# A change to a kernel

A Trainium2 kernel in raw Bass. Each change is traced through the code before it is run; then its result is given, and at the end why.

## The inputs

From the reference program:

~~~python
D_MODEL = 1024
BATCH = 1
SEQ = 256
DEPTH = 2
CTX_LEN = 256
GRID_W = 64
NORM_EPS = 1e-6
N_BRANCHES = 3
GLA_HEADS = 4
GLA_DK = D_MODEL // (2 * GLA_HEADS)
GLA_DV = D_MODEL // GLA_HEADS
GLA_QK = GLA_HEADS * GLA_DK
GLA_V = GLA_HEADS * GLA_DV
GLA_RANK = 16
GLA_TEMP = 16.0
GLA_CHUNK = 64
HEAD_DIM = 128
ATT_Q_HEADS = D_MODEL // HEAD_DIM
ATT_KV_HEADS = ATT_Q_HEADS // 4
ATT_GROUP = ATT_Q_HEADS // ATT_KV_HEADS
ATT_Q = ATT_Q_HEADS * HEAD_DIM
ATT_KV = ATT_KV_HEADS * HEAD_DIM
ROPE_THETA = 10000.0
Q_BLOCK = 128
LRU_WIDTH = D_MODEL
LRU_BLOCKS = 8
LRU_BW = LRU_WIDTH // LRU_BLOCKS
LRU_C = 8.0
LRU_CONV = 4
LRU_CONV_LEFT = 2
D_FF = 2816
FFN_CONV = 3
FFN_CONV_LEFT = 1
IN_SPLITS = (GLA_QK, GLA_QK, GLA_V, GLA_V, GLA_RANK, GLA_RANK,
             ATT_Q, ATT_KV, ATT_KV, LRU_WIDTH, LRU_WIDTH, N_BRANCHES * D_MODEL)
D_IN = 2 * GLA_QK + 2 * GLA_V + 2 * GLA_RANK + ATT_Q + 2 * ATT_KV + 2 * LRU_WIDTH + N_BRANCHES * D_MODEL
~~~

The reference program's inputs, by name, type and shape:

~~~text
x: float32 [1, 256, 1024]
c: float32 [1, 1024]
ctx: float32 [1, 256, 1024]
c_ctx: float32 [1024]
w_ada: float32 [2, 1024, 6144]
b_ada: float32 [2, 6144]
norm_gains: float32 [2, 4, 1024]
w_in: float32 [2, 1024, 9760]
gla_w_decay: float32 [2, 2, 16, 512]
gla_b_decay: float32 [2, 2, 512]
gla_norm_g: float32 [2, 1024]
att_q_norm_g: float32 [2, 128]
att_k_norm_g: float32 [2, 128]
lru_conv_w: float32 [2, 4, 1024]
lru_conv_b: float32 [2, 1024]
lru_w_gates: float32 [2, 2, 2, 8, 128, 128]
lru_b_gates: float32 [2, 2, 2, 1024]
lru_lambda: float32 [2, 2, 1024]
w_branch: float32 [2, 3, 1024, 1024]
w_out: float32 [2, 1024, 1024]
ffn_w_up: float32 [2, 1024, 5632]
ffn_conv_w: float32 [2, 3, 5632]
ffn_conv_b: float32 [2, 5632]
ffn_w_down: float32 [2, 2816, 1024]
~~~

## The kernel

This version passes the check below. Parts that the changes do not touch are left out, as marked.

~~~python
from contextlib import ExitStack
import numpy as np
import concourse.bass as bass
from concourse import mybir
F32 = mybir.dt.float32
F32R = mybir.dt.float32r
I32 = mybir.dt.int32
ALU = mybir.AluOpType
ACT = mybir.ActivationFunctionType
AX_X = mybir.AxisListType.X
P = 128
D_MODEL, SEQ, CTX, DEPTH, GRID_W = 1024, 256, 256, 2, 64
TOK = CTX + SEQ
KT = D_MODEL // P
EPS = 1e-6
HEADS, DK, DV, RANK, TEMP, CHUNK = 4, 128, 256, 16, 16.0, 64
NCH = TOK // CHUNK
AQ, AKV, HD = 8, 2, 128
BLOCKS = 8
D_FF = 2816
FT = D_FF // P
UK, UC = 4, 256
RAW, HI, LEAD = 7, 3, 2
# ... lines 24 to 35 left out
AK, AC = 2, 512
ADA_SUM = KT // AK
ADA_CHUNKS = DEPTH * 6 * D_MODEL // AC
# ... lines 39 to 48 left out
UNIT, PAIR_UNIT, LAST_UNIT, PAIR_AT = [], {}, {}, {}
for _l in range(DEPTH):
    for _n, _i in PAIR_ORDER:
        PAIR_AT[_l, _n, _i] = len(PAIR_AT)
# ... lines 53 to 59 left out
for _u, (_, _, _, _, _q) in enumerate(UNIT):
    PAIR_UNIT.setdefault(_q, _u)
    LAST_UNIT[_q] = _u
# ... lines 63 to 69 left out
RING, RING_W, RING_A = [], {}, {}
# ... lines 71 to 80 left out
class Chain:
    def __init__(self, eng, sem):
        self.eng, self.sem, self.k = eng, sem, 0
    def link(self, ins):
        ins.then_inc(self.sem, 1)
        self.k += 1
        self.eng.wait_ge(self.sem, self.k)
def build(nc, xt, cvec, weights, w_ada, w_gate, w_lr, w_dec, params, rope, out):
    with ExitStack() as ctx:
        def sb(name, shape, dt=F32):
            return ctx.enter_context(nc.sbuf_tensor(name, shape, dt))
        def sem(name):
            return ctx.enter_context(nc.semaphore(name))
        ident = sb("ident", [P, P])
        ones = sb("ones", [P, P])
        swap = sb("swap", [P, P])
        cs = sb("cs", [P, 2, SEQ])
        scanmask = sb("scanmask", [P, NCH, CHUNK])
# ... lines 99 to 104 left out
        mod = sb("mod", [P, DEPTH, 6 * KT, 2])
        gmod = sb("gmod", [P, DEPTH, 4, KT, 2])
        hbias = sb("hbias", [P, 32])
        sp = sb("sp", [P, 3, 16])
        wdec = sb("wdec", [2 * LRP, HEADS * DK])
# ... lines 110 to 115 stand in the diff
        rsum = sb("rsum", [P, 4, 2])
        SLOT = 4 * TOK
        base = -(-nc.sbuf_base // 64) * 64
        slots = (nc.sbuf_usable_end - base) // SLOT
        ctx.enter_context(nc.sbuf_tensor("arena", [P, slots * TOK], F32, align_bytes=64))
        def at(name, slot, shape, dt=F32, extra=0):
            size = 4 * int(np.prod(shape[1:]))
            assert slot * SLOT + extra + size <= slots * SLOT, (name, slot, size, slots)
            return nc.alloc_sbuf_tensor_at(name, shape, dt, offset=base + slot * SLOT + extra)
        def tiles(name, slot, n, dt=F32):
            return at(name, slot, [P, n, TOK], dt)
        X, H, WR, WH, M = 0, 8, 24, 24 + 2 * RAW, 24 + 2 * RAW + 2 * HI
# ... lines 128 to 141 left out
        gv = at("gv", M + 8, [P, TOK // P, HEADS * DV])
# ... lines 143 to 145 left out
        state = at("state", M + 25, [P, 2, NCH, DV])
        gl_ke, gl_c, gl_ki, gl_ep, gl_qd = (tiles(n, M + 33 + 2 * i, 2)
                                            for i, n in enumerate(("gl_ke", "gl_c", "gl_ki", "gl_ep", "gl_qd")))
        keT = at("keT", M + 43, [P, 2, TOK // P, P])
# ... lines 150 to 156 stand in the diff
        xc = tiles("xc", M + 36, BLOCKS)
        asq = [tiles(f"asq{i}", M + 44 + i, 1) for i in range(2)]
        arot = [at(f"arot{i}", s_, [P, 2, SEQ]) for i, s_ in enumerate((M + 46, M + 49))]
        astat = [tiles(f"astat{i}", M + 47 + i, 1) for i in range(2)]
# ... lines 161 to 168 left out
        sums_of = {n: [[tiles(f"{n}_{what}{i}", s_, 2) for what, s_ in zip(("squares", "scaled_squares", "cross"), v[i])]
# ... lines 170 to 175 left out
        ps = ctx.enter_context(nc.psum_tensor("ps", [P, 8, 512], F32))
        PAIR = [ps[:, 0:2], ps[:, 2:4]]
        KEEP = keep[:].bitcast(I32)
# ... lines 179 to 187 left out
        s_red, s_ada = sem("ada_columns_done"), sem("ada_columns_taken")
# ... lines 189 to 191 left out
        s_sqp, s_xy, s_acc = sem("scaled_squares_made"), sem("cross_made"), sem("sums_added")
        s_cs, s_bs, s_S = sem("scaled_squares_summed"), sem("cross_summed"), sem("next_sum_made")
        s_ym, s_gain = sem("branch_scaled"), sem("gains_made")
        s_nt, s_hhi, s_hf, s_h = sem("scaled_made"), sem("h_hi_made"), sem("h_full_made"), sem("h_made")
# ... lines 196 to 202 left out
        s_keT, s_keTc, s_att, s_attm = sem("keT_done"), sem("keT_copied"), sem("gla_att_done"), sem("gla_att_masked")
        s_kv, s_state, s_o = sem("kv_done"), sem("states_made"), sem("gla_o_done")
        s_ostat, s_oT, s_orstd, s_on = sem("o_rows_scaled"), sem("o_transposed"), sem("o_rstd"), sem("o_normed")
# ... lines 206 to 212 left out
        s_ahi, s_alo = sem("att_hi"), sem("att_lo")
        s_lz, s_ltz, s_lt = sem("lru_logits_done"), sem("lru_logits_taken"), sem("lru_exps_made")
        s_lin, s_ls, s_lh = sem("lru_inputs_made"), sem("lru_sqrt_made"), sem("lru_h_made")
# ... lines 216 to 221 stand in the diff
            a, b = PCOLS[name]
            return par[:, l, a:b]
        def c0_of(l):
            return 0 if l < DEPTH - 1 else CTX
# ... lines 226 to 238 left out
        def wait_pair_used(eng, q):
            eng.wait_ge(s_used, LAST_UNIT[q] + 1)
# ... lines 241 to 254 left out
        def _(sp_):
# ... lines 256 to 275 left out
            for k in range(0, KT, 2):
                sp_.wait_ge(s_x, KT * (2 * DEPTH - 1) + k + 2)
                sp_.dma_start(out[:, k:k + 2], x[:, k:k + 2, CTX:TOK]).then_inc(s_out, 16)
# ... lines 279 to 282 left out
        def _(pool):
# ... lines 284 to 337 left out
        def _(act):
            chain = Chain(act, s_c_act)
            link = chain.link
            A_ = nc.scalar.activation
            def hi(u):
                wait_raw(act, RING_W[u])
                if u >= HI:
                    act.wait_ge(s_used, u - HI + 1)
                A_(whi[u % HI][:], wraw[RING_W[u] % RAW][:], ACT.Copy).then_inc(s_hi, 1)
# ... lines 347 to 360 left out
            def branch(l, name, i, f):
                dst, norm = (mixed, 1) if name == "out" else (y2, 3)
# ... lines 363 to 367 left out
            def evac_first(q):
                l, name, i, _, _ = UNIT[PAIR_UNIT[q]]
                c0, pair_, done = c0_of(l), PAIR[q % 2], taken[q % 2]
# ... lines 371 to 373 left out
                if name == "gqk":
                    A_(gqk[:, i, 0, c0:], pair_[:, 0, c0:], ACT.Copy)
                    A_(gqk[:, i, 1, :], pair_[:, 1, :], ACT.Copy).then_inc(done, 1)
                elif name == "gv":
                    A_(gv[:, :, DV * i:DV * (i + 1)], pair_.rearrange("p a (b c) -> p (a b) c", c=256), ACT.Copy)\
                        .then_inc(done, 1)
                elif name == "akv" and i == 0:
                    A_(ak[:], pair_, ACT.Copy).then_inc(done, 1)
                elif name == "akv":
                    A_(av[:], pair_.rearrange("p a (b c) -> p (a b) c", c=256), ACT.Copy).then_inc(done, 1)
                elif name == "aq":
                    A_(aq[:, 2 * i:2 * i + 2, c0:], pair_[:, :, c0:], ACT.Copy).then_inc(done, 1)
# ... lines 386 to 391 left out
                elif name == "r":
                    A_(pair_[:, :, c0:], pair_[:, :, c0:], ACT.Silu).then_inc(s_rs, 1)
                elif name == "y":
                    ev_free(l, name, i)
                    A_(ev[:, :, c0:], pair_[:, :, c0:], ACT.Gelu_apprx_tanh).then_inc(done, 1)
                elif name in ("g0", "g1", "g2"):
                    ev_free(l, name, i)
                    A_(ev[:, :, c0:], pair_[:, :, c0:], ACT.Tanh, scale=0.5).then_inc(done, 1)
                elif name in ("out", "down"):
                    m = 2 * l + (name == "down")
                    squares, scaled_squares, _ = sums_of[name][min(i, 1)]
# ... lines 403 to 405 left out
                    if i == 2:
                        act.wait_ge(s_acc, 2 * m + 1)
                    A_(squares[:, :, c0:], pair_[:, :, c0:], ACT.Square).then_inc(done, 1)
                    if m < 2 * DEPTH - 1:
                        act.wait_ge(s_yt, 4 * m + i + 1)
                        A_(scaled_squares[:, :, c0:], (mixed if name == "out" else y2)[:, 2 * i:2 * i + 2, c0:], ACT.Square)                            .then_inc(s_sqp, 1)
# ... lines 412 to 420 left out
            def evac_second(q):
                l, name, i, _, _ = UNIT[PAIR_UNIT[q]]
# ... lines 423 to 435 left out
            def edge(u):
                q = UNIT[u - 1][4] if u and LAST_UNIT[UNIT[u - 1][4]] == u - 1 else -1
                if q >= 0:
                    evac_first(q)
                if u + LEAD < NU and u + LEAD not in LATE:
                    hi(u + LEAD)
                if q >= 0:
                    evac_second(q)
            def root(dst, src, done):
                link(A_(dst, src, ACT.Ln, scale=1.0 / D_MODEL, bias=eps[:]))
                A_(dst, dst, ACT.Exp, scale=-0.5).then_inc(done, 1)
            def make_h(l, n, src, c0):
                shift, gain, u0 = (3, 2, first_unit(l, "up")) if n % 2 else (0, 0, first_unit(l, "gqk"))
                for k in range(KT):
                    act.wait_ge(s_gain, 4 * l + gain + 1) if n else act.wait_ge(s_c_gain, 1 + k // UK)
                    act.wait_ge(s_nt, KT * n + k + 1)
                    for dst, done in ((hh, s_hhi), (src, s_hf)):
                        for s in segs_of(c0):
                            c = slice(s * CTX, (s + 1) * CTX)
# ... lines 455 to 462 stand in the diff
                squares, scaled_squares, _ = sums_of[name][2]
                branches = (mixed if name == "out" else y2)[:, 6:8, c0:]
# ... lines 465 to 475 stand in the diff
                branch(l, name, 3, 1).then_inc(taken[q % 2], 1)
                if not last:
                    wait_pair_taken(act, l, name, 3)
                    A_(scaled_squares[:, 1, c0:], branches[:, 1], ACT.Square).then_inc(s_sqp, 1)
# ... lines 480 to 491 left out
            for l in range(DEPTH):
# ... lines 493 to 498 left out
                if l == 0:
                    for j in range(4):
                        act.wait_ge(s_in[j], 16)
                        A_(sq[:, 2 * j:2 * j + 2], x[:, 2 * j:2 * j + 2], ACT.Square).then_inc(s_sq, 1)
# ... lines 503 to 512 left out
                u0 = first_unit(l, "gqk")
# ... lines 514 to 522 left out
                def decay_exps(h):
# ... lines 524 to 526 left out
                    A_(gl_ki[:], gl_c[:], ACT.Exp, scale=-1.0 / TEMP).then_inc(s_ge, 1)
# ... lines 528 to 532 left out
                def out_squares(h):
# ... lines 534 to 539 left out
                    A_(gstat[:, 1, t_first:], gstat[:, 1, t_first:], ACT.Exp, scale=-0.5).then_inc(s_orstd, 1)
# ... lines 541 to 560 left out
                def tile_square(t):
                    n = A_TILES * l + t
                    if t >= AKV:
                        wait_pair_taken(act, l, "aq", (t - AKV) // 2)
                    else:
                        wait_pair_taken(act, l, "akv", 0)
                    act.wait_ge(s_asd, n - 1) if n > 1 else None
                    A_(asq[n % 2][:, 0, att_from(l, t):], att_tile(t)[:, att_from(l, t):], ACT.Square).then_inc(s_asq, 1)
                def tile_rstd(t, bank):
# ... lines 570 to 572 left out
                    A_(astat[n % 2][:, 0, c:], ps[:, bank, c:], ACT.Ln, scale=1.0 / HD, bias=eps[:]).then_inc(s_aln, 1)
# ... lines 574 to 592 left out
                ua = first_unit(l, "aq", 1)
# ... lines 594 to 601 left out
                ub = ua + 2
                for h in range(AQ):
                    even, v = h % 2 == 0, ub + (5 * h + 1) // 2
                    first = (2 if l == 0 else 1) * h
                    for k in ((first, first + 1) if l == 0 else (first,)):
                        probT_copy(k)
# ... lines 608 to 627 stand in the diff
                        edge(v + 1)
                act.wait_ge(s_c4, l + 1)
                def lru_tanhs(n):
# ... lines 631 to 684 left out
        def _(dve):
            chain = Chain(dve, s_c_dve)
            link = chain.link
            V = nc.vector
            def lo(u):
                dve.wait_ge(s_hi, u + 1)
                s = RING_W[u] % RAW
                V.tensor_tensor(wlo[s][:], wraw[s][:], whi[u % HI][:].bitcast(F32), ALU.subtract).then_inc(s_lo, 1)
# ... lines 693 to 696 left out
            def take_mod(k):
# ... lines 698 to 700 left out
                V.tensor_tensor(mod[:, layer, t:t + 4, :], msum[:],
                                pcol(layer, "b_ada")[:, t:t + 4, None].broadcast_to([P, 4, 2]), ALU.add).then_inc(s_ada, 1)
# ... lines 703 to 714 left out
            def evac_first(q):
                l, name, i, _, _ = UNIT[PAIR_UNIT[q]]
                c0, pair_, done, two = c0_of(l), PAIR[q % 2], taken[q % 2], slice(2 * i, 2 * i + 2)
                if name == "lx":
# ... lines 719 to 725 left out
                    ins.then_inc(done, 1)
                elif name == "r":
                    dve.wait_ge(s_rs, 4 * l + i + 1)
                    V.tensor_tensor(gqk[:, i, :, c0:], pair_[:, :, c0:], gqk[:, i, :, c0:], ALU.mult).then_inc(done, 1)
# ... lines 730 to 733 left out
                elif name in ("b0", "b1", "b2"):
                    wait_pair_used(dve, q)
                    wait_pair_taken(dve, l, "g" + name[1], i)
                    dst = mixed[:, two, c0:] if name == "b1" else ev[:, :, c0:]
                    V.scalar_tensor_tensor(dst, ev[:, :, c0:], 1.0, pair_[:, :, c0:], ALU.add, ALU.mult).then_inc(done, 1)
                    if name != "b1":
                        wait_pair_taken(dve, l, name, i)
                        V.tensor_tensor(mixed[:, two, c0:], mixed[:, two, c0:], ev[:, :, c0:], ALU.add).then_inc(s_mix, 1)
                elif name == "up":
# ... lines 743 to 750 left out
                    ins.then_inc(done, 1)
                elif name in ("out", "down") and i < 3:
                    gather_sums(l, name, i)
            def cross(l, name, t0, t1, dst):
                c0, src = c0_of(l), mixed if name == "out" else y2
                return V.tensor_tensor(dst[:, t0 % 2:(t1 - 1) % 2 + 1, c0:], x[:, t0:t1, c0:], src[:, t0:t1, c0:], ALU.mult)
            def gather_sums(l, name, i):
                m, c0, last = 2 * l + (name == "down"), c0_of(l), 2 * l + (name == "down") == 2 * DEPTH - 1
                if not last:
                    dve.wait_ge(s_yt, 4 * m + i + 1)
                    if i == 2:
                        dve.wait_ge(s_acc, 2 * m + 1)
                    cross(l, name, 2 * i, 2 * i + 2, sums_of[name][min(i, 1)][2]).then_inc(s_xy, 1)
# ... lines 764 to 774 left out
                if i == 1:
                    ins.then_inc(s_acc, 1)
# ... lines 777 to 781 left out
                ins.then_inc(s_acc, 1)
            def evac_second(q):
                l, name, i, _, _ = UNIT[PAIR_UNIT[q]]
# ... lines 785 to 792 left out
                elif name == "up":
                    j = i % 2
                    dve.wait_ge(s_fs, FT * l + i + 1)
# ... lines 796 to 799 left out
            def edge(u):
                q = UNIT[u - 1][4] if u and LAST_UNIT[UNIT[u - 1][4]] == u - 1 else -1
                if u + LEAD - 4 in ADA_RUN:
                    copy_rows(ADA_RUN[u + LEAD - 4])
                if q >= 0:
                    evac_first(q)
                if u + LEAD < NU and u + LEAD not in LATE:
                    lo(u + LEAD)
                if u + LEAD - 6 in ADA_RUN:
                    take_mod(ADA_RUN[u + LEAD - 6])
                if q >= 0:
                    evac_second(q)
# ... lines 812 to 816 left out
            def low_tile(n, k, src, c0):
                dve.wait_ge(s_hf, KT * n + k + 1)
                V.tensor_tensor(hl[:, k, c0:], src[:, k, c0:], hh[:, k, c0:].bitcast(F32), ALU.subtract).then_inc(s_h, 1)
            def branch_tile(m, k, src, name, c0):
                V.tensor_tensor(src[:, k, c0:], src[:, k, c0:], root1[name][:, c0:], ALU.mult).then_inc(s_ym, 1)
            def residual_tile(m, k, src, c0):
                dve.wait_ge(s_ym, KT * m + k + 1)
                V.tensor_tensor(x[:, k, c0:], x[:, k, c0:], src[:, k, c0:], ALU.add).then_inc(s_x, 1)
            def boundary(l, name):
# ... lines 826 to 832 stand in the diff
                        if k == KT - 2:
                            wait_pair_taken(dve, l, name, 3)
                        V.tensor_tensor(two, two, root1[name][:, None, c0:].broadcast_to([P, 2, TOK - c0]), ALU.mult)\
                            .then_inc(s_ym, 2)
                        dve.wait_ge(s_ym, KT * m + k + 2)
                        V.tensor_tensor(x[:, k:k + 2, c0:], x[:, k:k + 2, c0:], two, ALU.add).then_inc(s_x, 2)
                    return
                n, root_ = m + 1, root1[name][:, c0:]
# ... lines 841 to 847 stand in the diff
                dve.wait_ge(s_r1, m + 1)
                dve.wait_ge(s_cs, m + 1)
                link(V.tensor_tensor(w, ps[:, 7, c0:], root_, ALU.mult))
                dve.wait_ge(s_bs, m + 1)
# ... lines 852 to 866 stand in the diff
            V.memset(csil32[:], 0.0).then_inc(s_ready, 1)
            link(V.memset(scanmask[:], 1.0))
            link(V.memset(scanmask[:, :, 0:1], 0.0))
# ... lines 870 to 873 left out
            for j in range(4):
                dve.wait_ge(s_sq, j + 1)
                if j:
                    ins = V.tensor_tensor(sq[:, 0:2], sq[:, 0:2], sq[:, 2 * j:2 * j + 2], ALU.add)
                    link(ins) if j < 3 else ins.then_inc(s_xs, 1)
            dve.wait_ge(s_par, 16)
            for l in range(DEPTH):
                c0, segs = c0_of(l), segs_of(c0_of(l))
                W = TOK - c0
                u0 = first_unit(l, "gqk")
# ... lines 884 to 891 left out
                else:
                    def scaled(k):
# ... lines 894 to 901 stand in the diff
                    scaled(0)
                    take_mod(1)
                    dve.wait_ge(s_ada, 2)
                    gains(0, 0, 0, UK).then_inc(s_c_gain, 1)
# ... lines 906 to 918 left out
                    dve.wait_ge(s_ada, 4)
                    gains(0, 0, UK, KT).then_inc(s_c_gain, 1)
# ... lines 921 to 948 left out
                def decayed_k(h):
# ... lines 950 to 955 left out
                    V.tensor_tensor(gl_ki[:, :, c0:], gl_ki[:, :, c0:], k[:, :, c0:], ALU.mult).then_inc(s_go, 1)
# ... lines 957 to 963 left out
                def mask_att(h):
                    n = h + HEADS * l
                    for d, end in enumerate((CHUNK - 1, 0)):
                        ins = V.tensor_copy(g_end[:, d], chunks(gl_ep[:, d])[:, :, end])
                    link(ins)
                    dve.wait_ge(s_amz, l + 1)
# ... lines 970 to 978 stand in the diff
                    dve.wait_ge(s_state, n * 4 + e) if e else None
                    last = min(2 * e + 1, NCH - 2)
# ... lines 981 to 999 left out
                def norm_out(h):
# ... lines 1001 to 1004 left out
                    ins.then_inc(s_on, 1)
# ... lines 1006 to 1008 left out
                V.memset(attm[:], 0.0).then_inc(s_amz, 1)
# ... lines 1010 to 1045 left out
                def tile_rope(t, bank):
# ... lines 1047 to 1052 left out
                    V.tensor_tensor(v, arot[n % 2][:, 0], arot[n % 2][:, 1], ALU.add).then_inc(s_arope, 1)
# ... lines 1054 to 1072 left out
                ua = first_unit(l, "aq", 1)
# ... lines 1074 to 1082 left out
                ub = ua + 2
                for h in range(AQ):
                    even, v = h % 2 == 0, ub + (5 * h + 1) // 2
                    first = (2 if l == 0 else 1) * h
                    for k in ((first, first + 1) if l == 0 else (first,)):
# ... lines 1088 to 1091 left out
                        if k != first and not even:
                            edge(v + 1)
                        if k + 1 < len(items):
# ... lines 1095 to 1106 stand in the diff
                            if even:
                                edge(v + 2)
                    if l and not even:
# ... lines 1110 to 1117 left out
                def lru_h(n):
# ... lines 1119 to 1127 left out
                    V.tensor_tensor(xc[:, n, c0:], l_h[:, 0, c0:], l_h[:, 1, c0:], ALU.add).then_inc(s_lh, 1)
# ... lines 1129 to 1149 left out
                for u in range(first_unit(l, "y", 1), first_unit(l, "up")):
                    edge(u)
                    if l == 0 and u == first_unit(0, "g2", 3):
                        dve.wait_ge(s_ada, 6)
                        gains(0, 1).then_inc(s_gain, 1)
                    if l == 0 and u == first_unit(0, "out", 1):
                        dve.wait_ge(s_ada, 10)
                        gains(0, 2).then_inc(s_gain, 1)
                boundary(l, "out")
                for u in range(first_unit(l, "up") + 2, first_unit(l, "down", 3) + DOWN_UNITS):
                    edge(u)
                    if l == 0 and u == first_unit(0, "up", 8):
                        dve.wait_ge(s_ada, 12)
                        gains(0, 3).then_inc(s_gain, 1)
                    if l == 0 and u == first_unit(0, "down", 1):
                        dve.wait_ge(s_ada, ADA_CHUNKS)
# ... lines 1166 to 1169 left out
        def _(pe):
            mm = nc.tensor.matmul
# ... lines 1172 to 1180 left out
            def ada_pick(k):
                pe.wait_ge(s_rowc, k + 1)
                pe.wait_ge(s_ada, k) if k else None
                for f in range(AC // P):
                    ins = nc.tensor.transpose(ps[:, 4, f * P:(f + 1) * P], ada_rows[:, f * P:(f + 1) * P], ident[:])
                ins.then_inc(s_red, 1)
# ... lines 1187 to 1190 left out
            def ready(l, name, i, h):
# ... lines 1192 to 1202 left out
                elif name == "down":
                    pe.wait_ge(s_b, split_count(l, "up", min(UK * (h + 1), FT) - 1))
            def part(u, k):
                l, name, i, h, q = UNIT[u]
                j, m, c0 = q % 2, UNITS_OF(name), c0_of(l)
                s, dst = RING_W[u] % RAW, PAIR[q % 2]
# ... lines 1209 to 1218 left out
                if name == "gv" or (name, i) == ("akv", 1):
                    rows = (k,) if k < 4 else (2 * k - 8, 2 * k - 7)
                    for r in rows:
                        for x_ in ((x_hi, x_lo) if k < 4 else (x_hi,)):
                            for kk in range(nk):
                                first = h == 0 and k < 4 and kk == 0 and x_ is x_hi and r % 2 == 0
                                ins = mm(dst[:, r // 2, 256 * (r % 2):256 * (r % 2 + 1)],
                                         x_[:, UK * h + kk, r * P:(r + 1) * P], w[:, kk, :], start=first,
                                         stop=h == m - 1 and k >= 4 and kk == nk - 1 and r % 2 == 1,
                                         skip_group_check=True)
# ... lines 1229 to 1238 left out
                if k == 5:
# ... lines 1240 to 1243 left out
                        ada_round(ADA_RUN[u - 1], 1)
                    if u - 3 in ADA_RUN:
                        ada_pick(ADA_RUN[u - 3])
# ... lines 1247 to 1261 stand in the diff
                    if part == 2 and kk == 0:
                        pe.wait_ge(s_lo, u + 1)
                    for r in range(2):
# ... lines 1265 to 1312 stand in the diff
                c0, segs = c0_of(l), segs_of(c0_of(l))
                if l == 0:
                    pe.wait_ge(s_c32, 1)
                    first_rounds(0)
# ... lines 1317 to 1324 left out
                u0 = first_unit(l, "gqk")
# ... lines 1326 to 1331 left out
                def ke_transposes(h):
                    n = h + HEADS * l
                    pe.wait_ge(s_go, n * 2 + 1)
                    if n:
                        pe.wait_ge(s_on, n)
# ... lines 1337 to 1342 left out
                def gla_att(h):
                    n = h + HEADS * l
                    pe.wait_ge(s_go, n * 2 + 2)
                    pe.wait_ge(s_qd, n + 1)
# ... lines 1347 to 1354 stand in the diff
                    pe.wait_ge(s_keTc, n + 1)
                    pe.wait_ge(s_state, n * 4 + e) if e else None
                    for d in range(2):
                        for p in range(2 * e, min(2 * e + 2, NCH - 1)):
                            c = CHUNK_ORDER[d][p]
                            r = slice((c % 2) * CHUNK, (c % 2 + 1) * CHUNK)
                            ins = mm(ps[:, 6 + c % 2, DV * d:DV * (d + 1)], keT[r, d, c // 2, :],
                                     gv[r, c // 2, DV * h:DV * (h + 1)], start=True, stop=True)
                    ins.then_inc(s_kv, 1)
                def gla_out(h):
# ... lines 1365 to 1376 stand in the diff
                            for c in (2 * t, 2 * t + 1):
                                p = CHUNK_ORDER[d].index(c)
                                if p == 0:
                                    continue
                                r = slice((c % 2) * CHUNK, (c % 2 + 1) * CHUNK)
                                ins = mm(ps[r, 4 + t // 2, DV * (t % 2):DV * (t % 2 + 1)],
                                         gl_qd[:, d, c * CHUNK:(c + 1) * CHUNK], state[:, d, p], start=False,
                                         stop=d == 1 and t % 2 == 1, tile_position=(0, (c % 2) * CHUNK),
                                         skip_group_check=True)
# ... lines 1386 to 1396 left out
                for x_ in (hh, hl):
                    for k in range(KT):
                        mm(ps[:, 7, :], lrh[:, k, :], x_[:, k, :], start=k == 0 and x_ is hh, stop=False)
                pe.wait_ge(s_lrl, l + 1)
# ... lines 1401 to 1407 stand in the diff
                parts(u0 + 4, 0, 12)
                for h in range(HEADS):
                    u = u0 + 6 + 4 * h
                    parts(u, 0, 2)
                    if h:
                        out_transposes(h - 1)
                    parts(u, 2, 4)
                    gla_att(h)
# ... lines 1416 to 1422 stand in the diff
                        wait_pair_taken(pe, l, "gv", 0)
                    else:
                        wait_pair_taken(pe, l, "gv", h)
# ... lines 1426 to 1436 left out
                def tile_stat(t, bank):
                    n, c = A_TILES * l + t, att_from(l, t)
                    pe.wait_ge(s_asq, n + 1)
                    mm(ps[:, bank, c:], ones[:], asq[n % 2][:, 0, c:], start=True, stop=True).then_inc(s_asd, 1)
                def tile_swap(t, bank):
                    n = A_TILES * l + t
                    pe.wait_ge(s_anorm, n + 1)
                    mm(ps[:, bank, 0:SEQ], swap[:], att_tile(t)[:, CTX:], start=True, stop=True).then_inc(s_arot, 1)
                def scores(k):
                    h, g = items[k]
                    pe.wait_ge(s_arope if g else s_anorm, A_TILES * l + AKV + h + 1)
# ... lines 1448 to 1464 left out
                def att_out(k):
# ... lines 1466 to 1468 left out
                    for st in range(2 * g + 2):
                        ins = mm(ps[:, 6, 0:SEQ], av[:, st, kv * HD:(kv + 1) * HD], probT[b][:, st, :],
                                 start=st == 0, stop=st == 2 * g + 1)
                    ins.then_inc(s_av, 1)
                ua = first_unit(l, "aq", 1)
# ... lines 1474 to 1493 stand in the diff
                        pe.wait_ge(s_arope, min(AKV + h + 2, A_TILES))
                        transposes(k)
                        parts(ub, b, b + 3)
# ... lines 1497 to 1502 left out
                        if h + 2 < AQ:
                            pe.wait_ge(s_aln, AKV + h + 2 + 1)
                        transposes(k + 1)
                        parts(ub, b + 7, b + 10)
                        att_out(k + 1)
# ... lines 1508 to 1514 stand in the diff
                        pe.wait_ge(s_arope, A_TILES * l + min(AKV + h + 2, A_TILES))
                        transposes(h)
                        parts(ub, b, b + 5)
                        att_out(h)
                        if h + 2 < AQ:
                            tile_stat(AKV + h + 2, 7)
                        parts(ub, b + 5, b + 11)
# ... lines 1522 to 1528 stand in the diff
                        pe.wait_ge(s_alo, n0 + len(items))
                        wait_pair_taken(pe, l, "lx", 3)
# ... lines 1531 to 1543 left out
                parts(first_unit(l, "y"), 0, 48)
                parts(first_unit(l, "g2"), 0, 96)
                parts(first_unit(l, "out"), 0, 36)
# ... lines 1547 to 1553 stand in the diff
def units(w, order):
    k_tiles = -(-w.shape[0] // (P * UK)) * UK
    if w.shape[0] < P * k_tiles:
# ... lines 1557 to 1562 left out
def lay_out(inputs):
# ... lines 1564 to 1569 left out
    for l in range(DEPTH):
# ... lines 1571 to 1573 left out
        def branches(n):
            return units(g["w_branch"][l, n], pair(0)[:4])
        parts = {
# ... lines 1577 to 1584 left out
        for _, name, i, h, _ in (v for v in UNIT if v[0] == l):
# ... lines 1586 to 1633 left out
~~~

## The check

Each version is built for the chip and then run in the instruction-level simulator with its race detector on. The run must end, and the outputs must be finite and agree with the reference within bounds. A version can fail by a data race, a semaphore race, a deadlock, NaN or inf, wrong values, a read of memory that it has not written, or a refusal by the build. The simulator fills memory that was never written with NaN and refuses most reads of bytes that still belong to an earlier tile.

## Change 1, to the kernel above

~~~diff
--- before.py
+++ after.py
@@ -110,6 +110,7 @@
         ssum = sb("ssum", [P, TOK])
         g_end = sb("g_end", [P, 2, NCH])
         one, eps = sb("one", [P, 1]), sb("eps", [P, 1])
+        gstat = sb("gstat", [P, 2, TOK // P])
         mx = sb("mx", [P, 4, 2])
         nb = sb("nb", [P, 4, 2])
         sums = sb("sums", [P, 4, 2])
@@ -150,7 +151,7 @@
         attm = tiles("attm", M + 45, 2)
         go = at("go", M + 47, [P, TOK // P, DV])
         lr = at("lr", M + 49, [2 * LRP, TOK])
-        gstat = at("gstat", M + 50, [P, 2, TOK // P])
+        atts = tiles("atts", M + 50, 1)
         prob = [tiles(f"prob{i}", M + 8 + 2 * i, 2) for i in range(2)]
         probT = [at(f"probT{i}", M + 12 + 2 * i, [P, TOK // P, SEQ]) for i in range(2)]
         bh, bl = tiles("bh", M + 20, KT, F32R), tiles("bl", M + 28, KT, F32R)
@@ -216,6 +217,7 @@
         s_c_act, s_c_dve = sem("act_chain"), sem("dve_chain")
         s_out = sem("out_stored")
         s_half, s_xs, s_yt = sem("first_tile_of_last_pair"), sem("x_squares_added"), sem("branch_tiles_made")
+        s_tsq, s_tadd = sem("first_tile_squares"), sem("first_tile_added")
         s_c_gain, s_S0 = sem("first_gains_made"), sem("first_sum_copied")
         block = ctx.enter_context(nc.Block())
         def pcol(l, name):
@@ -455,8 +457,8 @@
                             ins = A_(dst[:, k, c], src[:, k, c], ACT.Identity, scale=gmod[:, l, gain, k, s:s + 1],
                                      bias=MOD[l][:, 8 * shift + k, s:s + 1])
                         ins.then_inc(done, 1)
-                    if k == 2 or k == 5:
-                        hi(u0 + 2 + k // 5)
+                    if k == 2 or k == 4:
+                        hi(u0 + 1 + k // 2)
             def boundary(l, name):
                 m, c0, q = 2 * l + (name == "down"), c0_of(l), PAIR_AT[l, name, 3]
                 last, pair_ = m == 2 * DEPTH - 1, PAIR[q % 2]
@@ -465,11 +467,11 @@
                 if name == "down":
                     act.wait_ge(s_acc, 2 * m + 2)
                 act.wait_ge(s_half, m + 1)
-                A_(squares[:, 0, c0:], pair_[:, 0, c0:], ACT.Square)
+                A_(squares[:, 0, c0:], pair_[:, 0, c0:], ACT.Square).then_inc(s_tsq, 1)
                 branch(l, name, 3, 0).then_inc(s_yt, 1)
                 if not last:
                     act.wait_ge(s_yt, 4 * m + 4)
-                    A_(scaled_squares[:, 0, c0:], branches[:, 0], ACT.Square)
+                    A_(scaled_squares[:, 0, c0:], branches[:, 0], ACT.Square).then_inc(s_tsq, 1)
                     hi(LATE[m])
                 wait_pair_used(act, q)
                 A_(squares[:, 1, c0:], pair_[:, 1, c0:], ACT.Square).then_inc(s_sq, 1)
@@ -608,20 +610,19 @@
                         if k + 1 < len(items):
                             exps(k + 1)
                         if k == first:
-                            if even:
+                            if h == 0:
                                 edge(v)
                             if h + 2 < AQ:
                                 tile_square(AKV + h + 2)
+                            if even and h:
+                                edge(v)
                         elif not even:
                             edge(v + 1)
                         out_hi(k)
                         if k == first:
-                            if not even:
-                                edge(v)
                             if h + 2 < AQ:
                                 tile_rstd(AKV + h + 2, 7)
-                            if even:
-                                edge(v + 1)
+                            edge(v + 1 if even else v)
                         if (k != first or l) and even:
                             edge(v + 2)
                     if l and not even:
@@ -826,7 +827,13 @@
                 m, c0, q = 2 * l + (name == "down"), c0_of(l), PAIR_AT[l, name, 3]
                 u0 = LAST_UNIT[q] + 1
                 src, dst = (mixed, mixed) if name == "out" else (y2, nt0)
+                def add_first_tile(j, ready_, count):
+                    v = sums_of[name][0][j][:, 0, c0:]
+                    dve.wait_ge(ready_, count)
+                    return V.tensor_tensor(v, v, sums_of[name][2][j][:, 0, c0:], ALU.add)
+                dve.wait_ge(s_acc, 2 * m + 2)
                 if m == 2 * DEPTH - 1:
+                    add_first_tile(0, s_tsq, 2 * m + 1).then_inc(s_tadd, 1)
                     dve.wait_ge(s_r1, m + 1)
                     for k in range(0, KT, 2):
                         two = src[:, k:k + 2, c0:]
@@ -841,7 +848,10 @@
                 h0 = c0_of(l) if name == "out" else 0
                 w = sums_of[name][0][0][:, 1, c0:]
                 dve.wait_ge(s_yt, 4 * m + 4)
-                cross(l, name, 6, 7, sums_of[name][2][2])
+                cross(l, name, 6, 7, sums_of[name][2][2]).then_inc(s_tadd, 1)
+                add_first_tile(0, s_tsq, 2 * m + 1)
+                add_first_tile(1, s_tsq, 2 * m + 2)
+                add_first_tile(2, s_tadd, 2 * m + 1).then_inc(s_tadd, 1)
                 lo(LATE[m])
                 wait_pair_taken(dve, l, name, 3)
                 cross(l, name, 7, 8, sums_of[name][2][2]).then_inc(s_xy, 1)
@@ -852,15 +862,15 @@
                 link(V.scalar_tensor_tensor(w, ps[:, 5, c0:], 2.0, w, ALU.mult, ALU.add))
                 link(V.tensor_tensor(w, w, root_, ALU.mult))
                 V.tensor_tensor(ssum[:, c0:], w, ssum[:, c0:], ALU.add).then_inc(s_S, 1)
-                for k in range(KT + 2):
+                for k in range(KT + 1):
                     if k < KT:
                         branch_tile(m, k, src, name, c0)
                         residual_tile(m, k, src, c0)
                         scaled_tile(n, k, dst, h0, root2[name])
-                    if k > 1:
-                        low_tile(n, k - 2, dst, h0)
-                        if k - 2 == 2 or k - 2 == 5:
-                            lo(u0 + 2 + (k - 2) // 5)
+                    if k:
+                        low_tile(n, k - 1, dst, h0)
+                        if k - 1 == 2 or k - 1 == 4:
+                            lo(u0 + 1 + (k - 1) // 2)
             V.memset(ones[:], 1.0).then_inc(s_ready, 1)
             V.memset(one[:], 1.0).then_inc(s_ready, 1)
             V.memset(eps[:], EPS).then_inc(s_ready, 1)
@@ -894,8 +904,8 @@
                         scaled_tile(0, k, nt0, 0, root2["down"])
                     def first_low(k):
                         low_tile(0, k, nt0, 0)
-                        if k == 2 or k == 5:
-                            lo(u0 + 2 + k // 5)
+                        if k == 2 or k == 4:
+                            lo(u0 + 1 + k // 2)
                     copy_rows(0)
                     take_mod(0)
                     copy_rows(1)
@@ -970,9 +980,11 @@
                     dve.wait_ge(s_att, n + 1)
                     v = slice(c0 // P, TOK // P)
                     for d in range(2):
-                        V.copy_predicated(attm[:, d].rearrange("p (t c) -> p t c", c=P)[:, v],
-                                          KEEP[:, d:d + 1].broadcast_to([P, (TOK - c0) // P, P]),
-                                          ps[:, 4 + d].rearrange("p (t c) -> p t c", c=P)[:, v]).then_inc(s_attm, 1)
+                        ins = V.copy_predicated(attm[:, d].rearrange("p (t c) -> p t c", c=P)[:, v],
+                                                KEEP[:, d:d + 1].broadcast_to([P, (TOK - c0) // P, P]),
+                                                ps[:, 4 + d].rearrange("p (t c) -> p t c", c=P)[:, v])
+                    link(ins)
+                    V.tensor_tensor(atts[:, 0, c0:], attm[:, 0, c0:], attm[:, 1, c0:], ALU.add).then_inc(s_attm, 1)
                 def states(h, e):
                     n = h + HEADS * l
                     dve.wait_ge(s_kv, n * 4 + e + 1)
@@ -1095,12 +1107,9 @@
                             normalise(k + 1)
                         out_lo(k)
                         if k == first:
-                            if not even:
-                                edge(v)
                             if h + 2 < AQ:
                                 tile_norm(AKV + h + 2)
-                            if even:
-                                edge(v + 1)
+                            edge(v + 1 if even else v)
                         if k != first or l:
                             if h + 2 < AQ:
                                 tile_rope(AKV + h + 2, 7)
@@ -1247,15 +1256,16 @@
             def parts(u, a, b):
                 for k in range(a, b):
                     part(u + k // 6, k % 6)
-            def tile_part(u, kk, n):
+            def tile_part(u, kk, n, steps):
                 l, name, i, h, q = UNIT[u]
                 c0, dst, s, k = c0_of(l), PAIR[q % 2], RING_W[u] % RAW, UK * h + kk
-                if kk == 0:
+                if kk == 0 and 0 in steps:
                     if h == 0 and q >= 2:
                         pe.wait_ge(taken[q % 2], q // 2)
                     pe.wait_ge(s_hi, u + 1)
-                pe.wait_ge(s_hhi, KT * n + k + 1)
-                for part in range(3):
+                if 0 in steps:
+                    pe.wait_ge(s_hhi, KT * n + k + 1)
+                for part in steps:
                     w, x_ = ((whi[u % HI], hh), (whi[u % HI], hl), (wlo[s], hh))[part]
                     if part == 1:
                         pe.wait_ge(s_h, KT * n + k + 1)
@@ -1265,48 +1275,51 @@
                         c = 0 if name == "gqk" and r == 1 else c0
                         ins = mm(dst[:, r, c:], w[:, kk, r * P:(r + 1) * P], x_[:, k, c:], start=k == 0 and part == 0,
                                  stop=k == KT - 1 and part == 2)
-                if kk == UK - 1:
+                if kk == UK - 1 and 2 in steps:
                     ins.then_inc(s_used, 1)
             def first_rounds(k):
                 pe.wait_ge(ada_full[k], 64)
                 ada_round(k, 0)
                 ada_round(k, 1)
             def first_pairs(u, n):
-                for kk in range(UK):
+                for kk in range(UK + 1):
                     for p in range(2):
-                        tile_part(u + p, kk, n)
+                        if kk < UK:
+                            tile_part(u + p, kk, n, (0,))
+                    if kk == 0:
+                        continue
+                    for p in range(2):
+                        tile_part(u + p, kk - 1, n, (1, 2))
                     if n == 0:
-                        if kk in (1, 2):
-                            ada_pick(kk + 1)
-                        if kk < 2:
-                            first_rounds(kk + 2)
-                for kk in range(UK):
-                    tile_part(u + 2, kk, n)
+                        if kk in (2, 3):
+                            ada_pick(kk)
+                        if kk < 3:
+                            first_rounds(kk + 1)
+                for p, kk in ((0, 0), (0, 1), (1, 0), (0, 2), (1, 1), (0, 3), (1, 2), (1, 3)):
+                    tile_part(u + 2 + p, kk, n, (0, 1, 2))
             SUM_BANKS = ((6, 0), (7, 1), (5, 2))
             def early_sum(l, name, bank, j):
                 m, c0 = 2 * l + (name == "down"), c0_of(l)
-                pe.wait_ge(s_acc, 2 * m + 2)
+                pe.wait_ge(s_tadd, 2 * m + (1 if m == 2 * DEPTH - 1 else 2))
                 mm(ps[:, bank, c0:], ones[:], sums_of[name][0][j][:, 0, c0:], start=True, stop=False)
             def last_sum(l, name, bank, j):
                 m, c0 = 2 * l + (name == "down"), c0_of(l)
                 ready_, n, done = ((s_sq, 4 + m + 1, s_stat), (s_sqp, 4 * m + 4, s_cs), (s_xy, 4 * m + 4, s_bs))[j]
                 pe.wait_ge(ready_, n)
-                for t in range(2):
-                    ins = mm(ps[:, bank, c0:], ones[:], sums_of[name][2][j][:, t, c0:], start=False, stop=t == 1)
-                ins.then_inc(done, 1)
+                mm(ps[:, bank, c0:], ones[:], sums_of[name][2][j][:, 1, c0:], start=False, stop=True).then_inc(done, 1)
             def last_pair(l, name):
-                u, early = LAST_UNIT[PAIR_AT[l, name, 3]], c0_of(l) == 0
+                u = LAST_UNIT[PAIR_AT[l, name, 3]]
                 banks = SUM_BANKS[:1 if 2 * l + (name == "down") == 2 * DEPTH - 1 else 3]
                 steps = [(v, k) for ks in ((0, 1, 4), (2, 3, 5)) for v in (u - 1, u) for k in ks]
-                for n, (v, k) in enumerate(steps):
-                    if early and n == (10 if name == "out" else 9):
-                        for bank, j in banks:
-                            early_sum(l, name, bank, j)
+                for v, k in steps:
                     part(v, k)
                 for bank, j in banks:
-                    if not early:
-                        early_sum(l, name, bank, j)
+                    early_sum(l, name, bank, j)
                     last_sum(l, name, bank, j)
+                if len(banks) == 3:
+                    pe.wait_ge(s_ada, 4 + 7 if (l, name) == (0, "out") else ADA_CHUNKS)
+                    for _ in range(5 if c0_of(l) == 0 else 3):
+                        mm(ps[:, 4, :], ones[:], scanmask[:].rearrange("p n c -> p (n c)"), start=True, stop=True)
             pe.wait_ge(s_ready, READY)
             pe.wait_ge(s_const, CONSTS)
             for l in range(DEPTH):
@@ -1347,8 +1360,10 @@
                     pe.wait_ge(s_ostat, n) if n else None
                     for d in range(2):
                         for t in range(t_first, TOK // P):
-                            c = slice(t * P, (t + 1) * P)
-                            ins = mm(ps[:, 4 + d, c], gl_ki[:, d, c], gl_qd[:, d, c], start=True, stop=True)
+                            for j in range(2):
+                                c = slice(t * P + j * CHUNK, t * P + (j + 1) * CHUNK)
+                                ins = mm(ps[j * CHUNK:(j + 1) * CHUNK, 4 + d, c], gl_ki[:, d, c], gl_qd[:, d, c], start=True,
+                                         stop=True, tile_position=(0, j * CHUNK))
                     ins.then_inc(s_att, 1)
                 def gla_kv(h, e):
                     n = h + HEADS * l
@@ -1365,12 +1380,11 @@
                     n = h + HEADS * l
                     if h < HEADS - 1:
                         pe.wait_ge(s_gm, n + 2)
-                    pe.wait_ge(s_attm, n * 2 + 2)
+                    pe.wait_ge(s_attm, n + 1)
                     vals = slice(DV * h, DV * (h + 1))
                     for t in range(t_first, TOK // P):
-                        for d in range(2):
-                            mm(ps[:, 4 + t // 2, DV * (t % 2):DV * (t % 2 + 1)], attm[:, d, t * P:(t + 1) * P], gv[:, t, vals],
-                               start=d == 0 and t % 2 == 0, stop=False, skip_group_check=True)
+                        mm(ps[:, 4 + t // 2, DV * (t % 2):DV * (t % 2 + 1)], atts[:, 0, t * P:(t + 1) * P], gv[:, t, vals],
+                           start=t % 2 == 0, stop=False, skip_group_check=True)
                     pe.wait_ge(s_state, n * 4 + 4)
                     for t in range(t_first, TOK // P):
                         for d in range(2):
@@ -1401,7 +1415,6 @@
                 for k in range(KT):
                     ins = mm(ps[:, 7, :], lrl[:, k, :], hh[:, k, :], start=False, stop=k == KT - 1)
                 ins.then_inc(s_lrp, 1)
-                parts(u0 + 3, 0, 6)
                 pe.wait_ge(s_lr, l + 1)
                 pe.wait_ge(s_wdec, 32 * (l + 1))
                 decays(0)
@@ -1416,7 +1429,7 @@
                     parts(u, 4, 5)
                     ke_transposes(h)
                     parts(u, 5, 8)
-                    pe.wait_ge(s_attm, (h + HEADS * l) * 2 + 2)
+                    pe.wait_ge(s_attm, h + HEADS * l + 1)
                     if h < HEADS - 1:
                         decays(h + 1)
                     if h == 0:
@@ -1474,20 +1487,23 @@
                 ub = ua + 2
                 parts(ua, 0, 2)
                 out_transposes(HEADS - 1)
-                pe.wait_ge(s_on, HEADS * (l + 1))
                 for t in range(4):
+                    if t == 2:
+                        pe.wait_ge(s_on, HEADS * (l + 1))
                     tile_stat(t, 4 + t)
                     parts(ua, 2 + t, 3 + t)
-                parts(ua, 6, 8)
+                parts(ua, 6, 7)
                 for t in range(4):
                     pe.wait_ge(s_aln, A_TILES * l + t + 1)
                     tile_swap(t, 4 + t)
-                    parts(ua, 8 + t, 9 + t)
+                    parts(ua, 7 + t, 8 + t)
                 wait_pair_taken(pe, l, "akv", 1)
                 pe.wait_ge(s_arope, A_TILES * l + 4)
                 scores(0)
+                parts(ua, 11, 12)
+                parts(ub, 0, 2)
                 for h in range(AQ):
-                    b = 15 * h
+                    b = 15 * h + 2
                     if l == 0:
                         k = 2 * h
                         scores(k + 1)
@@ -1508,7 +1524,7 @@
                         parts(ub, b + 10, b + 13)
                         if h + 2 < AQ:
                             tile_swap(AKV + h + 2, 7)
-                        parts(ub, b + 13, b + 15)
+                        parts(ub, b + 13, min(b + 15, 15 * AQ))
                     else:
                         if h + 1 < AQ:
                             scores(h + 1)
@@ -1522,7 +1538,7 @@
                         if h + 2 < AQ:
                             pe.wait_ge(s_aln, A_TILES * l + AKV + h + 2 + 1)
                             tile_swap(AKV + h + 2, 7)
-                        parts(ub, b + 11, b + 15)
+                        parts(ub, b + 11, min(b + 15, 15 * AQ))
                 def lru_gates(n):
                     b = BLOCKS * l + n
                     if n == 0:
@@ -1547,7 +1563,7 @@
                 last_pair(l, "out")
                 u = first_unit(l, "up")
                 first_pairs(u, 2 * l + 1)
-                parts(u + 3, 0, 6 * (2 * FT - 3))
+                parts(u + 4, 0, 6 * (2 * FT - 4))
                 u = first_unit(l, "down")
                 parts(u, 0, 6 * (4 * DOWN_UNITS - 2))
                 last_pair(l, "down")
~~~

### Trace

1. Hunks in order.
 - `gstat` moves to its own allocation (32 bytes per partition). `atts` (one slot, 2048 bytes) takes M+50.
 - New semaphores `s_tsq` and `s_tadd`.
 - `make_h`, `boundary` and `first_low` issue hi/lo of u0+3 at tile 4 instead of 5. The low-tile lag falls from 2 to 1.
 - ACT `boundary`: two Squares increment `s_tsq`. DVE `boundary` adds tile 6 of three sums into `sums_of[name][0][j][:, 0]`.
 - The ACT and DVE attention edges move.
 - `mask_att` links its copy and adds both directions into `atts`; `s_attm` now counts 1 per head.
 - `tile_part` gains `steps`. `first_pairs` now also covers unit u+3.
 - `early_sum` changes its wait, and `last_sum` adds only tile 7. Dummy matmuls go to bank 4.
 - `gla_att` is split into 64-wide blocks. `gla_out` reads `atts`.
 - `parts(u0 + 3, 0, 6)` goes, and `up` starts at u+4.
 - The `s_on` wait moves to t == 2. Attention parts shift by 2.

2. Space. M = 24+14+6 = 44, so M+50 = slot 94, ending at 95 slots. Old `gstat` already needed slot 94, so only the 32 new bytes could cost a slot. The fixed allocations are partly left out, so no total can be formed. Printed neighbours: `lr` and `arot1` fill only slot M+49, and `go` fills M+47 and M+48. No printed tile shares M+50; hidden arena lines remain unseen.

3. `s_tsq` counts. m=0,1,2 give two each (6), and m=3 gives one (7). DVE waits 2m+1 for squares: 1, 3, 5, 7. It waits 2m+2 for scaled squares: 2, 4, 6. These match. `s_tadd`: the cross gives 2m+1 and the third add 2m+2. At m=3 the only increment reaches 7, and PE waits `2 * m + (1 if ...)` = 7. The third add waits for the cross it reads. Adds 0 and 1 carry no increment, but the VectorE queue is strict FIFO and PE waits on the later add 2.

4. Is each term counted once? `v` held tiles 0..5 and now gains tile 6; `last_sum` adds only `[:, 1]`, tile 7. The bank group is start=True, then start=False with stop=True. The scratch `w` is `[0][0][:, 1]`, disjoint from the `[:, 0]` that PE reads. The previous write of `v` is covered by `dve.wait_ge(s_acc, 2 * m + 2)`.

5. Can the boundary cycle? DVE waits for ACT's Squares. ACT needs `s_half` from PE's first six parts and its own `s_yt`. PE needs `s_tadd` only after all twelve parts. No loop is seen.

6. `first_pairs`. kk=0: high parts of tile 0. kk=1: high parts of tile 1, then (1,2) of tile 0. kk=4: only (1,2) of tile 3, and `s_used` rises for u, then u+1. The `s_lo` wait sits under part 2 and kk 0, so it still executes. The tail order ends unit u+2 at (0,3), before (1,3) ends u+3, so the `s_used` count keeps unit order.

7. Can hi(u0+3) at tile 4 deadlock? It waits for `s_used` u0+1, hence low tile 3. DVE does `low_tile` 3 in trip k=4 and `lo(u0+3)` after low tile 4 in trip 5. PE needs no tile 4 high part to finish u. Step (1,0) needs lo(u0+3), which comes before low tile 5. This closes. For n=0 the scaled/pick interleave in lines 906 to 918 is left out. The high part of tile kk needs only `scaled(kk)`, plausibly before the row work, but this is not shown.

8. Dropped hooks. `part` at k=5 performs `ada_round(ADA_RUN[u - 1], 1)` and `ada_pick(ADA_RUN[u - 3])`; `tile_part` performs none. Does unit up+3 lose one? Runs at up or up+2 would already have lost a hook to tile units up..up+2, so only a run at up+3 is newly broken. `dve.wait_ge(s_ada, 12)` stands after `edge(up+8)`, whose `take_mod` serves run unit up+4. That fits a run at up+4 exactly, though the table itself is left out.

9. Dummy matmuls. PE waits 4+7 = 11 at (0, out), else 24. DVE already waits for 10 at `out` 1 and for 24 at `down` 1, so 24 is reached. The 11th take depends on the hidden table. Bank 4's modulation reader is ordered by `s_ada`. `scanmask` is [P, 8, 64], flattened to 512 fp32 columns, one bank, written long before. The product is never used, and later users of the bank follow in PE order.

10. `gla_att`. Each block has 64 stationary columns, output partitions 64j..64j+63 and `tile_position=(0, j * CHUNK)`, so the column tile matches the output start. Off-diagonal quadrants are no longer written. `copy_predicated` still reads them, but `keep` must be zero there, since `gla_out` adds a state per 64-token chunk and cross-chunk terms would count twice. Stale values therefore do not pass into `attm`, which was memset to 0.

11. `atts`. `link(ins)` waits for the second masked copy, and VectorE FIFO covers the first. PE waits n+1 before gla_out(h). The next write to `atts` follows `s_att` of head h+1, which PE issues after gla_out(h), and matmuls complete in program order. Adding before multiplying by the same `gv` is linear. All printed `s_attm` waits became n+1 forms.

12. `s_on` at t == 2. Tiles 0 and 1 write banks 4 and 5, which `gla_att` frees by `s_ostat` alone; `ke_transposes` is the part guarded by `s_on`. Tiles 2 and 3 write banks 6 and 7, after the wait. `astat0` overlays `go`, but ACT writes it after `s_asd`, whose matmul follows the final transposes on PE.

13. Attention shift. `ua`: 0..2, 2..6, 6, 7..11, 11, making 12 parts. `ub`: 2 + 15h; the last trip ends at min(122, 120). h=0 reaches part 16, unit 2, whose hi comes from edge(0), kept early by `if h == 0`. h=1: edge 3 needs unit 2 finished, part 17 = b, issued before out_hi and tile_rstd can complete. Unit 5 (parts 30, 31) needs edge 3, after rstd, and PE waits for that same rstd for the swap. h=3: edge 8 needs part 47 = b. h=7 ends at unit 19. No cycle appears in the printed order.

14. Forecast. No fault follows from printed lines. Riskiest is the loss of `part` hooks for unit up+3, closed as far as the print allows by the `s_ada` 12 wait fitting run up+4. The riskiest new access is the `atts` overwrite, closed by `dve.wait_ge(s_att, n + 1)`. The version is expected to pass.

Verdict before the run: it passes the check (chance of passing: 77 in 100).

### Result

The version passed the check.

## Why change 1 passed

A near version deadlocked:

~~~text
DeadlockException: Deadlock detected!
simulate(): machine quiescent with 52 timeline(s) still parked — deadlock:
  core 0 I-1098: parked on SemWait { wait: SyncWait { sync_type: semaphore, id: 201, ant_name: Some("lru_logits_done"), wait_mode: sem_ge_imm, wait_value: Some(2), wait_reg: None }, receive_overhead_ns: 8 }
  core 0 I-1453: parked on SemWait { wait: SyncWait { sync_type: semaphore, id: 129, ant_name: Some("pair1_taken"), wait_mode: sem_ge_imm, wait_value: Some(6), wait_reg: None }, receive_overhead_ns: 4 }
[cut]
~~~

From that version to this one:

~~~diff
--- before.py
+++ after.py
@@ -611,7 +611,9 @@
                             exps(k + 1)
                         if k == first:
+                            if h == 0:
+                                edge(v)
                             if h + 2 < AQ:
                                 tile_square(AKV + h + 2)
-                            if even:
+                            if even and h:
                                 edge(v)
                         elif not even:
~~~

The fragile place is the ScalarE attention loop at h = 0. `tile_square(AKV + h + 2)` first runs `wait_pair_taken(act, l, "aq", (t - AKV) // 2)`, here with pair 1. That pair is evacuated by ScalarE itself: `edge(v)` with v = ub = ua + 2 follows the last unit of `aq` 1, so its `evac_first` issues the `aq` copy with `.then_inc(done, 1)`.

The change moves the edge behind the square for even heads, but keeps `if h == 0: edge(v)` in front. The near version lacked that exception. ScalarE then stood at a wait whose only increment came later in its own program, which no other engine can cure. The code's wait and increment decide this. The message's parked wait on "pair1_taken" for 6 is likely this one; it names neither engine nor source line, and `wait_pair_taken` and `PAIR_ORDER` are left out. The other parked timelines are likely downstream.

Later even heads can square first. At h = 2 the square needs `aq` 2, at h = 4 `aq` 3, likely taken by `edge(v + 2)` of h = 0 and `edge(v + 1)` of h = 1. At h = 6, `h + 2 < AQ` fails.

On a chip. No chip run of this version is shown, and a pass in the simulator leaves that open.

The trace in hindsight. Right outcome, but the main risk was not closed. Step 13 says unit 2's "hi comes from edge(0), kept early by `if h == 0`". Its part counts hold, but the early edge is required because it takes `aq` 1 before `tile_square` waits for it; that wait was never traced.

Step 8 is false in "after `edge(up+8)`, whose `take_mod` serves run unit up+4". The 8 in `first_unit(0, "up", 8)` is a pair index. At two units a pair this is likely up+16, so `take_mod` looks at up+12, and the "fits exactly" argument falls. The pass leaves no failure from the lost hooks.

Step 7 is false in "The high part of tile kk needs only `scaled(kk)`". For n=0 `make_h` also runs `act.wait_ge(s_c_gain, 1 + k // UK)`, so the high part of tiles 0 to 3 needs the first `gains` as well, which DVE makes after `dve.wait_ge(s_ada, 2)`.

Steps 2, 7, 8, 9 and 10 leaned on left-out lines or guesses: space, row work, `ADA_RUN`, the `keep` mask. The pass settles these for the simulator.

To carry over. When a change moves a step that waits ahead of an evacuation on the same in-order engine, check, first trip included, that the awaited increment is not issued by the evacuation now behind it.
